# A change to a kernel

A Trainium2 kernel in raw Bass for eight cores. Each change is traced through the code before it is run; then its result is given, and at the end why.

## The inputs

From the reference program:

~~~python
D_MODEL = 1024
BATCH = 8
SEQ = 2048
DEPTH = 1
DEC_BATCH = 128
DEC_SEQ = 8
PAST_LEN = 16384
PAGE_SIZE = 128
D_A = D_MODEL
D_B = D_MODEL
K_A = 3
K_B = 31
PLE_DIM = 256
EPS = 1e-6
LN_EPS = 1e-5
SPLITS = [D_A, 2 * D_A, 3 * D_A, 4 * D_A,
          4 * D_A + D_B, 4 * D_A + 2 * D_B, 4 * D_A + 3 * D_B,
          4 * D_A + 3 * D_B + D_MODEL]
D_IN = 4 * D_A + 3 * D_B + 2 * D_MODEL
kernel_name = "hybrid_shortconv_conformer_conv_decoder_step"
def setup_inputs(seed: int = 0) -> dict:
    key = jax.random.key(seed)
    ks = jax.random.split(key, 24)
    f32 = jnp.float32
    def nrm(k, shape, scale):
        return jax.random.normal(k, shape, f32) * scale
    return {
        "x_prompt": nrm(ks[0], (BATCH, SEQ, D_MODEL), 1.0),
        "x_sample": nrm(ks[1], (DEC_BATCH, DEC_SEQ, D_MODEL), 1.0),
        "state_conv_a": nrm(ks[2], (DEPTH, DEC_BATCH, K_A - 1, D_A), 1.0),
        "state_conv_b": nrm(ks[3], (DEPTH, DEC_BATCH, K_B - 1, D_B), 0.5),
        "p_prompt": nrm(ks[4], (DEPTH, BATCH, SEQ, PLE_DIM), 1.0),
        "p_sample": nrm(ks[5], (DEPTH, DEC_BATCH, DEC_SEQ, PLE_DIM), 1.0),
        "g_mix": 1.0 + nrm(ks[6], (DEPTH, D_MODEL), 0.02),
        "w_in": nrm(ks[7], (DEPTH, D_MODEL, D_IN), D_MODEL ** -0.5),
        "w_conv_a": nrm(ks[8], (DEPTH, K_A, D_A), K_A ** -0.5),
        "w_out_a": nrm(ks[9], (DEPTH, D_A, D_MODEL), D_A ** -0.5),
        "w_conv_b": nrm(ks[10], (DEPTH, K_B, D_B), K_B ** -0.5),
        "b_conv_b": nrm(ks[11], (DEPTH, D_B), 0.02),
        "ln_g": 1.0 + nrm(ks[12], (DEPTH, D_B), 0.02),
        "ln_b": nrm(ks[13], (DEPTH, D_B), 0.02),
        "w_out_b": nrm(ks[14], (DEPTH, D_B, D_MODEL), D_B ** -0.5),
        "w_o": nrm(ks[15], (DEPTH, D_MODEL, D_MODEL), D_MODEL ** -0.5),
        "w_pe": nrm(ks[16], (DEPTH, PLE_DIM, D_MODEL), PLE_DIM ** -0.5),
        "g_ple": 1.0 + nrm(ks[17], (DEPTH, D_MODEL), 0.02),
        "w_pg": nrm(ks[18], (DEPTH, D_MODEL, D_MODEL), D_MODEL ** -0.5),
        "g_final": 1.0 + nrm(ks[19], (D_MODEL,), 0.02),
    }
~~~

## The kernel

This version passes the check below. Parts that the changes do not touch are left out, as marked.

~~~python
import contextlib
import numpy as np
import concourse.bass as bass
import concourse.mybir as mybir
from concourse.bass_utils import run_bass_kernel_spmd
F32 = mybir.dt.float32
BF16 = mybir.dt.bfloat16
AF = mybir.ActivationFunctionType
ALU = mybir.AluOpType
D = 1024
NCH = 8
EPS = 1e-6
LN_EPS = 1e-5
NTOK = 2176
NTB = 1152
# ... lines 16 to 19 left out
BLOCKS = [
# ... lines 21 to 25 left out
WP = HV + NP
WS = 19 * 16
# ... lines 28 to 30 left out
RP, RS = 8 * WP, 8 * WS
SEXT0 = 6 * D
HMAX = NTB // 2
# ... lines 34 to 47 left out
class Block:
    def __init__(self, bi):
        blk = BLOCKS[bi]
        self.bi, self.row0, self.wb, self.pb = bi, blk["row0"], blk["wb"], blk["pb"]
# ... lines 52 to 57 left out
        self.nt = self.N // 128
        self.tiles = [self.row0 + 128 * i for i in range(self.nt)]
# ... lines 60 to 63 left out
    def scols(self, a):
        return a[:, :, self.pb:self.wb]
# ... lines 66 to 81 left out
class Queue:
    def __init__(self, e, sems, tally, done):
        self.e, self.sems, self.tally, self.done, self.seen = e, sems, tally, done, {}
    def wait_ge(self, *steps):
        for step in steps:
            if step is not None:
                sem, n = self.tally.value(step)
                if self.seen.get(sem, 0) < n:
                    self.seen[sem] = n
                    self.e.wait_ge(self.sems[sem], n)
    def inc(self, *steps):
        self.tally.mark(self.done, 1, steps)
        return self.sems[self.done], 1
    def landed(self, sem, *steps):
        self.tally.mark(sem, 16, steps)
        return self.sems[sem], 16
# ... lines 98 to 110 left out
class Steps:
    def __init__(self, q, tally):
        self.q, self.tally, self.left, self.used = q, tally, {}, []
    def nothing(self, *a, **k):
# ... lines 115 to 121 stand in the diff
    norm = norm_silu = silu_z = yb_mul = gate_tanh = merge = merge_sum = nothing
    out_proj = out_res = out_turn = emb = emb_act = emb_act_half = emb_add = final_scale = last_add = last_scale = state_out = nothing
def walk(v):
    left, weights = v.left, v.tally.weights
    blocks = [Block(i) for i in range(len(BLOCKS))]
    count = dict(unit=0, stat=0, pair=0, tmp=0, wdif=0)
    pairs = [0, 1, 2, 3]
    def new(what):
        count[what] += 1
        return count[what] - 1
# ... lines 132 to 145 left out
    def wuse(nm, j, c0=0):
        t = len(v.used)
        v.used.append((nm, c0, j))
        if weights:
            if t >= ring["nl"]:
                pump(NRING)
            assert t < ring["nl"] and weights[t] == (nm, c0, j)
# ... lines 153 to 160 left out
    for b in blocks:
        nxt = [] if b.last else blocks[b.bi + 1].tiles
        XU += nxt[0:2]
        for i in range(b.nt):
            XU.append(b.tiles[i])
            XU += nxt[i + 1:i + 2] if i else []
    XB = len(XU) - blocks[1].nt
# ... lines 168 to 186 left out
    def stat(src, after, half=False, sink=None):
# ... lines 188 to 200 left out
    def do_block(B):
        bi, U, nt, last = B.bi, B.U, B.nt, B.last
        nxt = [] if last else blocks[bi + 1].tiles
# ... lines 204 to 209 left out
        def product8(un, t, u, sis=(0, 1), src="u"):
            for si in sis:
                v.product(B, un, t, src, u, si)
        def proj(t, u, src="u"):
# ... lines 214 to 247 left out
        def conv(j):
# ... lines 249 to 252 left out
            te, to = talloc(), talloc()
# ... lines 254 to 350 left out
        def seven(key, keep, evac, fill, mid, order=(1, 0)):
# ... lines 352 to 404 left out
        def short_pair(j, filler):
# ... lines 406 to 428 left out
            def mid(end):
                short_taps(j, 0, taps[0])
# ... lines 431 to 554 left out
        def gates(br, c0, ja, jb, *parts, mids=()):
# ... lines 556 to 560 left out
            def mid(end):
                for _ in range(len(todo) if end else 1):
                    if todo:
                        todo.pop(0)()
            tg[br, ja], tg[br, jb] = seven_gates(c0, ja, jb, step, mid)
# ... lines 566 to 579 stand in the diff
            edge = ti in (0, nt - 1)
# ... lines 581 to 595 stand in the diff
            be, bg = palloc(), palloc()
            if ti < nt - 1:
                be, bg = bg, be
# ... lines 599 to 607 left out
            left["u2", ti % 2] = (("mm", bg[0], 1),)
            embs[ti] = be
        def emb_add(ti):
            v.emb_add(B, ti, embs[ti])
            emptied(embs[ti], ("E1", bi, ti))
            if not (last and ti == nt - 2):
# ... lines 614 to 617 left out
        if bi == 0:
# ... lines 619 to 632 left out
            def turn(i, b):
                v.turn(i, b)
                left["ps", b] = (("uT", 0, i),)
# ... lines 636 to 799 left out
        for i, j in enumerate(BORDER):
# ... lines 801 to 810 left out
            if i == 5:
                left["xs", 0] = left["xs", 1] = (*left["us", bi], ("mg", bi, "a", 6, U - 1))
            if i in (0, 5):
                xload((XB if last else 0) + 2 + 2 * (i // 4))
            if i == 1:
                for k in range(2):
                    v.last_weight(B, "wpe", k)
                if nxt:
                    v.load_gfin()
                v.gate_weight_load(B, 7)
            if i == 2:
                v.load_p(B)
            if i == 3 and nxt:
                gm = [t for t in pool if t[1] != own[-1][1]][0]
                pool.remove(gm)
                v.load_gmix(B, gm)
            for k in {3: (0, 1), 4: (2, 3), 5: (4, 5, 6)}.get(i, ()):
                v.gate_weight_load(B, k)
            if i == 6 and nxt:
                k = xuse(nxt[0])
                s = stat(("xs", xslot(k)), [("x", k)], sink=0)
                v.scale_next(k, xslot(k), s, 0, gm)
                xdone(k, ("xn", 0))
            if i == 7 and nxt:
                k = xuse(nxt[1])
                pre[1] = k, stat(("xs", xslot(k)), [("x", k)], sink=1)
            if bi == 1 and i == 2:
# ... lines 838 to 845 stand in the diff
        out_res(1, *got)
        for t in range(nt):
            if t == nt - 1:
                out_turn(t)
# ... lines 850 to 863 stand in the diff
                pre[t + 2] = k, stat(("xs", xslot(k)), [("x", k)])
        if last:
            v.state_out()
            c = new("stat")
            new("stat")
            v.last_add(B, nt - 1, embs[nt - 1], c)
            final(nt - 2)
            v.last_scale(B, nt - 1, c)
        else:
            emb_add(nt - 1)
            final(nt - 1)
    for B in blocks:
# ... lines 876 to 878 left out
    left[key] = left.get(key, ()) + left.get(("tmp", i), ())
def emit(nc, tally):
    def din(name, shape):
        return nc.dram_tensor(name, shape, F32, kind="ExternalInput").ap()
    def dout(name, shape):
        return nc.dram_tensor(name, shape, F32, kind="ExternalOutput").ap()
# ... lines 885 to 903 left out
    vd = [nc.dram_tensor(f"vd{i}", [NCH, 2, 128, WP], BF16).ap() for i in range(2)]
    lnd = [nc.dram_tensor(f"lnd{i}", [2, Block(i).N], F32).ap() for i in range(2)]
    wpgd = nc.dram_tensor("wpgd", [NCH, 128, D], BF16).ap()
    vsd = nc.dram_tensor("vsd", [NCH, 2, 128, WS], BF16).ap()
    with contextlib.ExitStack() as st:
        def sb(name, shape, dt):
            return st.enter_context(nc.sbuf_tensor("t_" + name, shape, dt))
        idb = sb("idb", [128, 128], BF16)
# ... lines 912 to 918 left out
        uT = sb("uT", [128, NCH, NTB], BF16)
# ... lines 920 to 925 left out
        R = [regb[:, RP * i:RP * (i + 1)] for i in range(2)]
        Rs = [regb[:, 2 * RP + RS * i:2 * RP + RS * (i + 1)] for i in range(2)]
# ... lines 928 to 936 left out
        vts = [vta[:, 4 * WP + 2 * WS * i:4 * WP + 2 * WS * (i + 1)].rearrange("p (s w) -> p s w", s=2)
# ... lines 938 to 945 left out
        xn, xb = [[mis[:, 2 * D * q + D * i:2 * D * q + D * i + D] for i in range(2)] for q in range(2)]
        xo = [xn[0], xn[1], xb[0], xb[1]]
        u2Ts = [mis[:, 4 * D + D * i:4 * D + D * i + D].rearrange("p (k t) -> p k t", t=128) for i in range(2)]
# ... lines 949 to 952 left out
        pgo = [t[:, 12 * HMAX:12 * HMAX + D] for t in (xsb, mis)]
# ... lines 954 to 963 left out
        ps = st.enter_context(nc.psum_tensor("ps", [128, 8, 512], F32))
        psb = ps.bitcast(BF16)
        sem = {nm: st.enter_context(nc.semaphore(nm)) for nm in SEMAPHORES}
        def pp(B, un):
            return ps[:, un[1]:un[1] + 2, 0:B.wb]
# ... lines 969 to 973 left out
        def tile_half(B, t, h, s):
            return tile(B, t)[:, B.n * h + B.wb * s:B.n * h + B.wb * s + B.wb]
        def us(B):
            return [(mis if q < 3 else xsb)[:, 4 * B.n * (q % 3):4 * B.n * (q % 3 + 1)].rearrange(
                "p (k t) -> p k t", k=4) for q in range(4)]
        def quarter(B, kp):
# ... lines 980 to 985 stand in the diff
            return a.rearrange("p (h m) -> p h m", h=2)
        def gate_in(pg, k):
# ... lines 988 to 991 left out
        ntiles = [Block(0).nt, Block(1).nt]
        class Tensor(Steps):
# ... lines 994 to 997 left out
            def turn(self, i, b):
                q = self.q
                q.wait_ge("idb", ("xo", i), *self.left.get(("ps", b), ()))
                for k in range(NCH):
                    mm = q.e.transpose(out=psb[:, b, k * 128:(k + 1) * 128], in_=xo[i % 4][:, k * 128:(k + 1) * 128],
                                       identity=idb[:])
                mm.then_inc(*q.inc(("turned", i)))
            def product(self, B, un, t, src, u, si, part=None):
                q, b = self.q, un[1] + si
                ks = range(NCH) if part is None else range(4 * part, 4 * part + 4)
                c0 = B.uw * u + B.wb * si
                of = {"u": uT, "ya": yaT, "yb": cbufb}[src]
                q.wait_ge(("w", t))
# ... lines 1011 to 1017 stand in the diff
                    mm = q.e.matmul(ps[:, b, 0:B.wb], lhsT=ring[t % NRING][:, 128 * k:128 * k + 128],
                                    rhs=of[:, k, c0:c0 + B.wb], start=(k == 0), stop=(k == NCH - 1))
                if ks[-1] == NCH - 1:
                    mm.then_inc(*q.inc(("mm", un[0], si)))
            def conv(self, B, j, t, parts):
                q, w_ = self.q, ring[t % NRING]
                sizes = [(NP, WP, 4, R[j % 2]), (64, WS, 64, Rs[j % 2])]
                q.wait_ge(("w", t), ("R", B.bi, j))
                if B.sw:
                    q.wait_ge(("Rs", B.bi, j))
                for i_, (un, (w, wr, hop, src)) in enumerate(zip(parts, sizes)):
                    for r in range(2):
                        q.wait_ge(*self.left.get(("ps", un[1] + r), ()))
                        for i in range(4):
                            for g in range(4):
                                wc = ((2 * g + r) * 4 + i) * 32
                                c0 = wr * (2 * g + r) + hop * i
                                mm = q.e.matmul(ps[32 * g:32 * g + 32, un[1] + r, 0:w], lhsT=w_[:, wc:wc + 32],
                                                rhs=src[:, c0:c0 + w], start=(i == 0), stop=(i == 3),
# ... lines 1037 to 1039 left out
            def layer_stats(self, B, un, lt):
                q, w = self.q, B.N // 4
                for i, (src, nm) in enumerate(((accs, "accs"), (accq, "accq"))):
                    q.wait_ge("onesf", (nm, B.bi, 7, 0), (nm, B.bi, 7, 1), *self.left.get(("ps", un[1] + i), ()))
# ... lines 1044 to 1048 left out
            def seven(self, B, at, p, b, wsrc, usrc, s, first):
                q, bi, wb = self.q, B.bi, B.wb
                c0 = wb * s
# ... lines 1052 to 1056 left out
                else:
                    w = dif[wsrc[0]][wsrc[1]][wsrc[2]]
                    q.wait_ge(("gw", *at[:-1], (0, 1, 3)[wsrc[2]]))
# ... lines 1060 to 1066 stand in the diff
                if first:
                    q.wait_ge(*self.left.get(("ps", b), ()))
                elif p in (3, 4):
# ... lines 1070 to 1074 left out
                for k in range(4):
                    mm = q.e.matmul(ps[:, b, 0:wb], lhsT=w[:, 128 * k:128 * k + 128], rhs=src[:, k],
                                    start=first and k == 0, stop=k == 3, skip_group_check=True)
                mm.then_inc(*q.inc(("p", *at, p)))
            def out_proj(self, B, ti, un, kh):
                q = self.q
                for k, h in kh:
                    if k == BORDER[0]:
                        q.wait_ge(*self.left.get(("ps", un[1] + h), ()))
                    q.wait_ge(("m", B.bi, k, B.U - 1), ("wo", B.bi, k))
                    mm = q.e.matmul(ps[:, un[1] + h, :], lhsT=yaT[:, k, 128 * ti:128 * ti + 128],
                                    rhs=wo_t[:, k, 512 * h:512 * h + 512],
# ... lines 1087 to 1103 stand in the diff
                        if k == 0:
                            q.wait_ge(*self.left.get(("ps", be[1] + h), ()))
                        q.wait_ge(("wpe", B.bi, k))
                        mm = q.e.matmul(ps[:, be[1] + h, :], lhsT=pT[:, k, 128 * ti:128 * ti + 128],
                                        rhs=wpe_t[:, k, 512 * h:512 * h + 512], start=(k == 0), stop=(k == 1))
                        if k == 1:
                            mm.then_inc(*q.inc(("mm", be[0], h)))
                for k, h in [(k, h) for h in range(2) for k in range(NCH)] if split else \
# ... lines 1112 to 1118 stand in the diff
                        mm.then_inc(*q.inc(("mm", bg[0], h)))
        class Scalar(Steps):
            def begin(self):
                q = self.q
                q.e.dma_start(out=vecs[:], in_=vecs_d).then_inc(*q.landed("vecs", "vecs"))
                q.wait_ge("mhalf")
                q.e.activation(out=ssq[:, 63:64], in_=mhalf[:], func=AF.Square)
            def stat(self, k, src, after, half, sink):
                q = self.q
                of = {"x0": x0, "xs": xsh, "A": Abuf, "B": Bbuf}[src[0]][src[1]]
                to = junk if sink is None else xn[sink]
                q.wait_ge(*after, *(self.left.get("junk", ()) if sink is None else ()))
                if sink is not None:
                    q.wait_ge(*self.left.get(("us", 0), ()))
                q.e.activation(out=h2(to), in_=of, func=AF.Square, accum_out=ssq[:, k:k + 1]).then_inc(*q.inc(("sq", k)))
            def scale_x0(self, i, k, act):
                q = self.q
                if act:
                    q.wait_ge(("x0", i), ("rsd", k), ("turned", i - 4))
                    q.e.activation(out=h2(xo[i % 4]), in_=x0[i], func=AF.Copy, scale=rsd[:, k:k + 1]) \
# ... lines 1139 to 1144 left out
            def conv_out(self, B, j, parts, te, to):
                q = self.q
                for i, un in enumerate(parts):
# ... lines 1148 to 1152 left out
                    q.wait_ge(*self.left.get(("tmp", to), ()))
                    q.e.activation(out=cols(B.ph(tmp_at(B, to))), in_=first, func=AF.Identity, scale=vcol(V_MB),
                                   bias=vcol(V_BCONVS, j)).then_inc(*q.inc(("to", B.bi, j, i)))
            def square_sum(self, B, j, p, t):
# ... lines 1157 to 1163 left out
                to = tmp_at(B, t) if type(t) is int else tile(B, t)
                q.wait_ge(*self.left.get(("tmp", t) if type(t) is int else t[0:2], ()))
                q.e.activation(out=to[:, 0:B.n], in_=cbuf[:, j, r0:r0 + B.n], func=AF.Square) \
                    .then_inc(*q.inc(("cc", B.bi, j, p)))
            def layer_stats(self, B, un, lt):
# ... lines 1169 to 1172 left out
                q.e.activation(out=tm, in_=ps[:, un[1], 0:w], func=AF.Copy, scale=-1.0 / D).then_inc(*q.inc(("ln.m", bi)))
# ... lines 1174 to 1179 left out
            def short_s(self, B, j, u, bh, bc, t):
                q = self.q
                q.wait_ge(("mm", bh[0], 1), *self.left.get(("tmp", t), ()))
                q.e.activation(out=B.two(tmp_at(B, t)), in_=pp(B, bh), func=AF.Copy).then_inc(*q.inc(("sh", B.bi, j, u)))
            def short_tap0(self, B, j, t):
                q = self.q
                q.wait_ge(("sx", B.bi, j), ("s", B.bi, j, 0), *self.left.get(("tmp", t), ()))
                q.e.activation(out=B.two(tmp_at(B, t)), in_=sext[:, :, 0:NP], func=AF.Copy, scale=vcol(V_WCA, 3 * j)) \
# ... lines 1188 to 1192 left out
            def seven_copy(self, B, at, n, to, b):
                q = self.q
                if to[0] == "ps":
                    out = ps[:, to[1], 0:B.wb]
                    q.wait_ge(("p", *at, 1 if n == 1 else 5))
                    q.wait_ge(*(self.left.get(to, ()) if n == 1 else [("ev", *at, 0, 0)]))
                else:
                    out, buf = quarter(B, to)
                    q.wait_ge(("p", *at, 2), *self.left.get(buf, ()))
                q.e.activation(out=out, in_=ps[:, b, 0:B.wb], func=AF.Copy).then_inc(*q.inc(("cp", *at, n)))
            def seven_gate(self, B, at, w, h, s, t, src, step):
                q, out = self.q, tile_half(B, t, h, s)
                q.wait_ge(step, *self.left.get(t[0:2], ()))
                q.e.activation(out=out, in_=out if src is None else ps[:, src, 0:B.wb], func=AF.Tanh, scale=0.5) \
                    .then_inc(*q.inc(("ev", *at, w, h)))
            def seven_silu(self, B, at, h, tz, src, step):
                q = self.q
                q.wait_ge(step, *self.left.get(("tmp", tz), ()))
                q.e.activation(out=tmp_at(B, tz)[:, B.n * h:B.n * h + B.n], in_=ps[:, src, 0:B.wb], func=AF.Silu) \
# ... lines 1212 to 1227 left out
            def gate_weight_scale(self, k):
                q = self.q
                q.wait_ge("vecs", ("pgs", k), ("keep", 0, 7))
                if k >= 2:
                    q.wait_ge(("pgd", k - 2))
                q.e.activation(out=pgo[k % 2], in_=gate_in(PG, k), func=AF.Copy, scale=vcol(V_GPLE, k)) \
                    .then_inc(*q.inc(("pgm", k)))
            def out_res(self, B, ti, un, k, slot, edge):
                q, sl = self.q, ti % 2
                q.wait_ge(*self.left.get(("xb", sl), ()))
                for h in ((0, 1), (1, 2)) if edge else ((0, 2),):
# ... lines 1239 to 1250 stand in the diff
                q.e.activation(out=Bbuf[sl], in_=ps[:, bg[1]:bg[1] + 2, :], func=AF.Tanh, scale=rsd[:, k:k + 1]) \
                    .then_inc(*q.inc(("G", B.bi, ti)))
            def emb_act_half(self, B, ti, h, bg, k):
# ... lines 1254 to 1263 left out
            def last_scale(self, B, ti, c):
                q, Bt, row0 = self.q, Bbuf[ti % 2], B.tiles[ti]
                q.wait_ge(("lg", 1), ("lr",))
                q.e.activation(out=Bt[:, 1], in_=Bt[:, 1], func=AF.Copy, scale=rsd[:, c:c + 1]).then_inc(*q.inc(("ly", 1)))
                q.wait_ge(("ly", 1))
                q.e.dma_start(out=y_d[row0:row0 + 128, 512:1024], in_=Bt[:, 1]).then_inc(*q.landed("yl1", ("yl", 1)))
        class Vector(Steps):
# ... lines 1271 to 1287 left out
            def turn(self, i, b):
                q = self.q
                q.wait_ge("vecs", ("turned", i))
                q.e.tensor_tensor(out=uT[:, :, 128 * i:128 * i + 128],
                                  in0=psb[:, b, :].rearrange("p (k t) -> p k t", t=128),
                                  in1=vecs[:, V_GMIX:V_GMIX + 8].unsqueeze(2).to_broadcast([128, NCH, 128]),
                                  op=ALU.mult).then_inc(*q.inc(("uT", 0, i)))
            def glu(self, B, j, u, bv, bg, t):
# ... lines 1296 to 1298 left out
                if gj >= 2:
                    q.wait_ge(("vd", gj - 2))
                    if gj - 2 < NCH:
                        q.wait_ge(("vdh", gj - 2))
                    if B.sw:
                        q.wait_ge(("vsd", gj - 2))
# ... lines 1305 to 1322 left out
            def conv_out(self, B, j, parts, te, to):
                q, bi = self.q, B.bi
                for i, un in enumerate(parts):
# ... lines 1326 to 1331 left out
                    q.wait_ge(("to", bi, j, i))
# ... lines 1333 to 1335 left out
                q.e.stream_shuffle(cbuf[:, j, B.n:B.N], tmp_at(B, to)[:, 0:B.n], SWAP).then_inc(*q.inc(("c", bi, j)))
# ... lines 1337 to 1367 left out
            def short_taps(self, B, j, u, t, has0):
# ... lines 1369 to 1377 left out
                for i, (cols, prev, cur) in enumerate(parts):
# ... lines 1379 to 1399 left out
                q.e.tensor_tensor(out=tz, in0=pp(B, bb), in1=tz, op=ALU.mult).then_inc(*q.inc(("z", B.bi, j, u)))
            def half_sums(self, B, k):
                q, n, us_ = self.q, B.n, us(B)
# ... lines 1403 to 1409 stand in the diff
            def weight_sums(self, B, key, ta, tb, d):
                q = self.q
# ... lines 1412 to 1415 left out
                if d[0] == "wd":
                    q.wait_ge(*[("vd", 8 * B.bi + i) for i in (6, 7)], *[("vdh", i) for i in (6, 7) if not B.bi])
# ... lines 1418 to 1424 left out
            def seven_plus(self, B, at, n, to, b, kp):
                q, wb = self.q, B.wb
                v22 = quarter(B, kp)[0]
                q.wait_ge(("p", *at, 3), ("cp", *at, 2)) if n == 1 else q.wait_ge(("cp", *at, 3))
                q.e.tensor_tensor(out=ps[:, to[1], 0:wb] if n == 1 else v22, in0=ps[:, b, 0:wb], in1=v22, op=ALU.add) \
                    .then_inc(*q.inc(("pl", *at, n)))
            def seven_mul(self, B, at, h, tz, tv, src, step):
# ... lines 1432 to 1434 left out
                q.e.tensor_tensor(out=a, in0=tmp_at(B, tv)[:, 0:B.n] if src is None else ps[:, src, 0:B.wb], in1=a,
# ... lines 1436 to 1459 left out
                    .then_inc(*q.inc(("m", B.bi, j, u)))
            def scale_next(self, k, slot, s, ti, gm):
# ... lines 1462 to 1468 stand in the diff
            def out_res(self, B, ti, un, k, slot, edge):
                q, sl = self.q, ti % 2
                q.wait_ge(("x", k))
                if ti >= 2:
                    q.wait_ge(("E", B.bi, ti - 2))
                for h in ((0, 1), (1, 2)) if edge else ((0, 2),):
                    q.wait_ge(("mm", un[0], h[1] - 1))
# ... lines 1476 to 1487 stand in the diff
                q.e.scalar_tensor_tensor(out=Bbuf[sl], in0=Bbuf[sl], scalar=1.0, in1=ps[:, be[1]:be[1] + 2, :],
                                         op0=ALU.add, op1=ALU.mult).then_inc(*q.inc(("E1", B.bi, ti)))
# ... lines 1490 to 1513 left out
        class Pool(Steps):
            def identity(self):
                q = self.q
                q.wait_ge("onesf")
                q.e.affine_select(out=idb[:], in_=onesf[:], pattern=[[1, 128]], compare_op=ALU.is_equal, fill=0.0,
                                  base=0, channel_multiplier=-1).then_inc(*q.inc("idb"))
            def load_weight(self, t, key):
                q, k = self.q, t % NRING
                nm, c0, j = key
                src = w_in[c0 * NCH + j, :, :] if nm == "in" else {"oa": w_oa, "ob": w_ob, "cv": w_cv}[nm][j, :, :]
                q.wait_ge(*self.left.get(("ring", k), ()))
                q.e.dma_start(out=ring[k][:, :], in_=src).then_inc(*q.landed(f"ring{k}", ("w", t)))
# ... lines 1526 to 1533 left out
            def sample_hist(self, j):
                q = self.q
                if j >= 2:
                    q.wait_ge(("vsd", j - 2))
                q.e.dma_start(out=vts[j % 2][:, :, 0:240], in_=sb_d[128 * j:128 * j + 128, :, :]) \
                    .then_inc(*q.landed(f"vts{j % 2}", ("vtsh", j)))
# ... lines 1540 to 1562 left out
            def short_keep(self, B, j):
                q = self.q
                sk = skeep[:, j, :].rearrange("p (s w) -> p s w", s=2)
                to = sk[:, :, 0:1] if B.last else halo_s[:, j, :].unsqueeze(2)
# ... lines 1567 to 1571 left out
            def last_weight(self, B, nm, k):
                q = self.q
                to, src = {"wo": (wo_t, w_o), "wpe": (wpe_t, w_pe)}[nm]
                q.wait_ge(("yb", B.bi, k, B.U - 1) if nm == "wo" else ("m", B.bi, 0, B.U - 1))
                q.e.dma_start(out=to[:, k, :], in_=src[128 * k:128 * k + 128, :]) \
                    .then_inc(*q.landed(f"{nm}{k}", (nm, B.bi, k)))
            def load_p(self, B):
                q = self.q
                q.wait_ge(("m", B.bi, 1, B.U - 1))
                q.e.dma_start(out=pT[:, :, 0:B.N], in_=pT_d[:, :, B.row0:B.row0 + B.N].rearrange("q p t -> p q t")) \
                    .then_inc(*q.landed("pT", ("pT", B.bi)))
            def drain(self):
                self.q.e.drain()
# ... lines 1585 to 1595 left out
        class Sync(Steps):
            def x0_in(self, i):
                q = self.q
                sem_ = f"x0_{i}" if i < NXS + 4 else "xs0"
                q.e.dma_start(out=x0[i], in_=h2(x_d[128 * i:128 * i + 128, :])).then_inc(*q.landed(sem_, ("x0", i)))
            def begin(self):
# ... lines 1602 to 1605 left out
                q.e.dma_start(out=hista[:], in_=sa_d).then_inc(*q.landed("hista", "hista"))
# ... lines 1607 to 1609 left out
            def load_x(self, u, slot, row):
                q = self.q
                q.wait_ge(*self.left.get(("xs", slot), ()))
                q.e.dma_start(out=xs[slot], in_=x_d[row:row + 128, :]).then_inc(*q.landed(f"xs{slot}", ("x", u)))
            def glu_out(self, B, j):
# ... lines 1615 to 1617 left out
                q.e.dma_start(out=vd[bi][j, :, :, h0:].rearrange("s p w -> p s w"), in_=vtf[v][:, :, h0:]) \
                    .then_inc(*q.landed(f"vd{v}", ("vd", gj)))
                if not B.last:
                    q.e.dma_start(out=vd[bi + 1][j, :, :, 0:HV].rearrange("s p w -> p s w"), in_=vt[v][:, :, NP - HV:]) \
                        .then_inc(*q.landed(f"vdh{v}", ("vdh", gj)))
                if B.sw:
                    q.wait_ge(("vt2", j))
                    q.e.dma_start(out=vsd[j].rearrange("s p w -> p s w"), in_=vts[v][:]) \
                        .then_inc(*q.landed(f"vsd{v}", ("vsd", gj)))
                q.wait_ge(("vk", gj))
                q.e.dma_start(out=(vs_d if B.sw else vk_d)[128 * j:128 * j + 128, :, :],
                              in_=vkeeps[j % 3][:, :, 0:64 if B.sw else 15]).then_inc(*q.landed(f"vk{j % 3}", ("ko", gj)))
                q.wait_ge(("vd", gj), *self.left.get(("R", v), ()))
                if bi:
                    q.wait_ge(("vdh", j))
                q.e.dma_start(out=R[v][:, 0:RP - 4], in_=shifted(vd[bi][j], WP, 1, 1, RP - 4)) \
                    .then_inc(*q.landed(f"R{v}", ("R", bi, j)))
                if B.sw:
                    q.wait_ge(("vsd", gj))
                    q.e.dma_start(out=Rs[v][:, 0:RS - 48], in_=shifted(vsd[j], WS, 0, 16, RS - 48)) \
                        .then_inc(*q.landed(f"Rs{v}", ("Rs", bi, j)))
            def layer_spread(self, B, lt):
                q, w, bi = self.q, B.N // 4, B.bi
                q.wait_ge(("ln.x", bi))
                q.e.dma_start(out=lnd[bi].rearrange("q (g w) -> g q w", g=4),
                              in_=tile(B, lt)[0:128:32, 2 * w:4 * w].rearrange("p (q w) -> p q w", q=2)) \
                    .then_inc(*q.landed("lnw", ("lnw", bi)))
                q.wait_ge(("lnw", bi))
                for u in range(B.U):
                    for i, dst in enumerate((accs, accq)):
                        q.e.dma_start(out=B.rng(dst, u),
                                      in_=lnd[bi][i:i + 1, B.uw * u:B.uw * u + B.uw].to_broadcast([128, B.uw])) \
                            .then_inc(*q.landed(f"ln{i}{u}", ("ln", bi, u, i)))
            def gate_weight_in(self, k):
# ... lines 1652 to 1656 left out
                q.e.dma_start(out=gate_in(PG, k), in_=w_pg[128 * k:128 * k + 128, :]) \
                    .then_inc(*q.landed(f"pgs{k % 2}", ("pgs", k)))
            def gate_weight_scale(self, k):
                q = self.q
                q.wait_ge(("pgm", k))
                q.e.dma_start(out=wpgd[k], in_=pgo[k % 2]).then_inc(*q.landed(f"pgo{k % 2}", ("pgd", k)))
            def gate_weight_load(self, B, k):
# ... lines 1664 to 1667 left out
                q.e.dma_start(out=wpg_t[:, k, :], in_=wpgd[k]).then_inc(*q.landed(f"wpg{k}", ("wpg", B.bi, k)))
            def load_gfin(self):
                q = self.q
                q.wait_ge(("pgm", 6))
                q.e.dma_start(out=gfin[:], in_=gfin_d).then_inc(*q.landed("gfin", "gfin"))
            def load_gmix(self, B, gm):
# ... lines 1674 to 1688 stand in the diff
                q.e.dma_start(out=h2(y_d[row0:row0 + 128, :]), in_=Bbuf[ti % 2]) \
                    .then_inc(*q.landed(f"y{ti % 2}", ("y", B.bi, ti)))
            def carry_state(self):
                q = self.q
                q.e.dma_start(out=hist_d[:, 0:480], in_=sb_d.rearrange("c s w -> c (s w)")).then_inc(*q.landed("hist", "hist"))
            def state_out(self):
                q = self.q
                q.wait_ge(("keep", 0, 7), ("keep", 1, 7))
                q.e.dma_start(out=sk_d, in_=skeep[:]).then_inc(*q.landed("sk", "sk"))
            def last_scale(self, B, ti, c):
                q, row0 = self.q, B.tiles[ti]
                q.wait_ge(("lg", 0))
                q.e.dma_start(out=y_d[row0:row0 + 128, 0:512], in_=Bbuf[ti % 2][:, 0]).then_inc(*q.landed("yl0", ("yl", 0)))
            def end(self):
                n0, n1 = ntiles
                self.q.wait_ge(("yl", 0), ("yl", 1), "sk", "hist", *[("ko", 8 + j) for j in range(5, 8)],
# ... lines 1705 to 1708 left out
            walk(Tensor(Queue(e, sem, tally, "pe_done"), tally))
# ... lines 1710 to 1714 left out
            walk(Vector(Queue(e, sem, tally, "dve_done"), tally))
# ... lines 1716 to 1720 left out
            sp = Sync(Queue(e, sem, tally, "sp_done"), tally)
            walk(sp)
            sp.end()
# ... lines 1724 to 1730 stand in the diff
           g_mix, w_in, w_conv_a, w_out_a, w_conv_b, b_conv_b, ln_g, ln_b,
           w_out_b, w_o, w_pe, g_ple, w_pg, g_final):
    f = lambda a: np.ascontiguousarray(np.asarray(a, dtype=np.float32))
# ... lines 1734 to 1755 left out
    for ph in range(2):
        for s in range(4):
            for i in range(4):
                for g in range(8):
                    for half in range(2):
                        tap = 8 * i + 2 * s + ph - (half ^ (g & 1))
                        if 0 <= tap < 31:
                            for j in range(NCH):
                                c0 = 128 * j + 16 * g
                                cv[j, ph, ci, s, g, i, half, ci] = wcb[tap, c0:c0 + 16]
# ... lines 1766 to 1797 left out
    R = res.results
# ... lines 1799 to 1814 left out
~~~

## The check

Each version is built for the chip and then run in the instruction-level simulator with its race detector on. The run must end, and the outputs must be finite and agree with the reference within bounds. A version can fail by a data race, a semaphore race, a deadlock, NaN or inf, wrong values, a read of memory that it has not written, or a refusal by the build. The simulator fills memory that was never written with NaN and refuses most reads of bytes that still belong to an earlier tile.

## Change 1, to the kernel above

~~~diff
--- before.py
+++ after.py
@@ -115,7 +115,7 @@
         pass
     begin = identity = load_x0 = fill = stat = scale_x0 = turn = load_weight = load_x = sample_hist = nothing
     last_weight = gate_weight_in = gate_weight_scale = gate_weight_load = nothing
-    scale_next = transpose_next = load_gmix = load_gfin = load_p = carry_state = drain = nothing
+    scale_next = load_gmix = load_gfin = load_p = carry_state = drain = nothing
     product = glu = glu_out = conv = conv_out = square_sum = layer_stats = layer_spread = nothing
     short_in = short_s = short_tap0 = short_taps = short_gate = short_keep = branch_z = nothing
     half_sums = weight_sums = seven = seven_copy = seven_plus = seven_gate = seven_silu = seven_mul = nothing
@@ -566,14 +566,17 @@
             ready[br, ja] = ready[br, jb] = "ev", bi, c0, ja, U - 1, 0, 1
             rest()
             touch(*(q[:1] if nq > 1 else []), 1, 0, q[(nq - 1) % 2])
-        def out_proj(ti):
+        def out_proj(ti, mid=None):
             un = palloc()
             k = xuse(B.tiles[ti])
             edge = ti in (0, nt - 1)
             kh = [(k_, h) for h in range(2) for k_ in BORDER[:-1]] + [(BORDER[-1], h) for h in range(2)] \
                 if ti == 0 else [(k_, h) for h in range(2) for k_ in BORDER] if edge else \
                 [(k_, h) for k_ in BORDER for h in range(2)]
-            v.out_proj(B, ti, un, kh)
+            v.out_proj(B, ti, un, kh[0:8])
+            if mid:
+                mid()
+            v.out_proj(B, ti, un, kh[8:])
             return un, k
         rs2, rs3 = {}, {}
         def out_res(ti, un, k):
@@ -581,15 +584,13 @@
             v.out_res(B, ti, un, k, xslot(k), edge)
             emptied(un, ("A", bi, ti))
             xdone(k, ("A", bi, ti))
-            if not edge:
-                v.transpose_next(B, "u2", ti, None)
-                left["xb", ti % 2] = (("u2T", bi, ti),)
             rs2[ti] = stat(("A", ti % 2), [("A", bi, ti)], half=True)
         def out_turn(ti):
             un = palloc()
-            v.out_turn(B, ti, un)
-            left["ps", un[1]] = (("u2h", bi, ti, 0),)
-            left["ps", un[1] + 1] = (("u2h", bi, ti, 1),)
+            more = ti < len(nxt)
+            v.out_turn(B, ti, un, more)
+            for h in range(2):
+                left["ps", un[1] + h] = (("uTh", 1, ti, h) if more else ("u2h", bi, ti, h),)
             left["xb", ti % 2] = (("turned2", bi, ti, 1),)
         embs = {}
         def emb(ti, split=False):
@@ -838,8 +839,6 @@
                 v.carry_state()
             if i == 5 and last:
                 v.drain()
-        if nxt:
-            v.transpose_next(B, "uT", 0, blocks[1])
         out_res(0, *out_proj(0))
         got = out_proj(1)
         out_turn(0)
@@ -850,14 +849,13 @@
             if t > 0:
                 emb_add(t - 1)
             if 0 < t < nt - 1:
-                out_res(t + 1, *out_proj(t + 1))
+                out_res(t + 1, *out_proj(t + 1, lambda: out_turn(t)))
             if t > 0 and not (last and t == nt - 1):
                 final(t - 1)
             if t + 1 < len(nxt):
                 k, s = pre.pop(t + 1)
                 v.scale_next(k, xslot(k), s, t + 1, gm)
                 xdone(k, ("xn", t + 1))
-                v.transpose_next(B, "uT", t + 1, blocks[1])
             emb(t, split=last and t == nt - 1)
             if t + 2 < len(nxt):
                 k = xuse(nxt[t + 2])
@@ -980,6 +978,8 @@
             if kp[0] == "pool":
                 return tile_half(B, *kp[1:]), kp[1][0:2]
             return tmp_at(B, kp[1])[:, 0:B.n], kp
+        def uT_in(bi, *tiles):
+            return [("uTh", 1, i, h) for i in range(*tiles) for h in range(2)] if bi else [("uT", 0, i) for i in range(*tiles)]
         def vcol(off, j=0):
             return vecs[:, off + j:off + j + 1]
         def h2(a):
@@ -1011,7 +1011,7 @@
                 if ks[0] == 0:
                     q.wait_ge(*self.left.get(("ps", b), ()))
                 if src == "u":
-                    q.wait_ge(*[("uT", B.bi, i) for i in range(c0 // 128, (c0 + B.wb + 127) // 128)])
+                    q.wait_ge(*uT_in(B.bi, c0 // 128, (c0 + B.wb + 127) // 128))
                 for k in ks:
                     if src != "u":
                         q.wait_ge((src, B.bi, k, u if src == "ya" else B.U - 1))
@@ -1060,7 +1060,7 @@
                 if usrc[0] == "u":
                     k0, c0 = usrc[1], c0 + B.n * usrc[2]
                     src = uT[:, k0:k0 + 4, c0:c0 + wb]
-                    q.wait_ge(*[("uT", bi, i) for i in range(c0 // 128, (c0 + wb + 127) // 128)])
+                    q.wait_ge(*uT_in(bi, c0 // 128, (c0 + wb + 127) // 128))
                 else:
                     src = us(B)[usrc[1]][:, :, c0:c0 + wb]
                     q.wait_ge(("us", bi, usrc[1]))
@@ -1087,17 +1087,19 @@
                                     start=(k == BORDER[0]), stop=(k == BORDER[-1]))
                     if k == BORDER[-1]:
                         mm.then_inc(*q.inc(("mm", un[0], h)))
-            def out_turn(self, B, ti, un):
+            def out_turn(self, B, ti, un, more):
                 q = self.q
                 for h in range(2):
                     q.wait_ge("idb", ("xb", B.bi, ti, h), *self.left.get(("ps", un[1] + h), ()))
-                    for k in range(4 * h, 4 * h + 4):
-                        mm = q.e.transpose(out=psb[:, un[1] + h, (k % 4) * 128:(k % 4 + 1) * 128],
-                                           in_=xb[ti % 2][:, k * 128:(k + 1) * 128], identity=idb[:])
-                    mm.then_inc(*q.inc(("turned2", B.bi, ti, h)))
+                    if more:
+                        q.wait_ge(("xn", ti))
+                    for i, src in enumerate((xb[ti % 2], xn[ti % 2])[0:1 + more]):
+                        for k in range(4):
+                            mm = q.e.transpose(out=psb[:, un[1] + h, 512 * i + 128 * k:512 * i + 128 * k + 128],
+                                               in_=src[:, 512 * h + 128 * k:512 * h + 128 * k + 128], identity=idb[:])
+                    mm.then_inc(*q.inc(("turned2", B.bi, ti, h), *([("turnx", ti)] if more and h else [])))
             def emb(self, B, ti, be, bg, split):
                 q, sl = self.q, ti % 2
-                edge = ti in (0, B.nt - 1)
                 q.wait_ge(("pT", B.bi))
                 for k in range(2):
                     for h in range(2):
@@ -1112,7 +1114,7 @@
                         [(k, h) for k in range(NCH) for h in range(2)]:
                     if k == 0:
                         q.wait_ge(*self.left.get(("ps", bg[1] + h), ()))
-                    q.wait_ge(("u2h", B.bi, ti, k // 4) if edge else ("u2T", B.bi, ti), ("wpg", B.bi, k))
+                    q.wait_ge(("u2h", B.bi, ti, k // 4), ("wpg", B.bi, k))
                     mm = q.e.matmul(ps[:, bg[1] + h, :], lhsT=u2Ts[sl][:, k, :], rhs=wpg_t[:, k, 512 * h:512 * h + 512],
                                     start=(k == 0), stop=(k == NCH - 1))
                     if k == NCH - 1:
@@ -1239,12 +1241,16 @@
                     q.wait_ge(("A", B.bi, ti) if h[1] == 2 else ("A0", B.bi, ti))
                     q.e.activation(out=h2(xb[sl])[:, h[0]:h[1]], in_=Abuf[sl][:, h[0]:h[1]], func=AF.Copy) \
                         .then_inc(*q.inc(*[("xb", B.bi, ti, i) for i in range(*h)]))
-            def out_turn(self, B, ti, un):
+            def out_turn(self, B, ti, un, more):
                 q = self.q
                 q.wait_ge(("turned2", B.bi, ti, 1), *self.left.get(("u2", ti % 2), ()))
                 q.e.activation(out=u2Ts[ti % 2][:, 4:8, :],
                                in_=psb[:, un[1] + 1, 0:512].rearrange("p (k t) -> p k t", t=128), func=AF.Copy) \
                     .then_inc(*q.inc(("u2h", B.bi, ti, 1)))
+                if more:
+                    q.e.activation(out=uT[:, 4:8, 128 * ti:128 * ti + 128],
+                                   in_=psb[:, un[1] + 1, 512:1024].rearrange("p (k t) -> p k t", t=128), func=AF.Copy) \
+                        .then_inc(*q.inc(("uTh", 1, ti, 1)))
             def emb_act(self, B, ti, bg, k):
                 q, sl = self.q, ti % 2
                 q.wait_ge(("mm", bg[0], 1), ("rsd", k), *self.left.get(("B", sl), ()))
@@ -1403,7 +1409,7 @@
                 u11, u12, u21, u22 = uT[:, 0:4, 0:n], uT[:, 4:8, 0:n], uT[:, 0:4, n:B.N], uT[:, 4:8, n:B.N]
                 o, a, b, op = [(us_[0], u21, u22, ALU.add), (us_[1], us_[0], u11, ALU.subtract),
                                (us_[2], u12, us_[1], ALU.subtract), (us_[3], u11, u21, ALU.subtract)][k]
-                q.wait_ge(*[("uT", B.bi, i) for i in range(B.nt)], *self.left.get(("us", 1 - B.bi), ()))
+                q.wait_ge(*uT_in(B.bi, B.nt), *self.left.get(("us", 1 - B.bi), ()))
                 if k in (1, 2):
                     q.wait_ge(("us", B.bi, k - 1))
                 q.e.tensor_tensor(out=o, in0=a, in1=b, op=op).then_inc(*q.inc(("us", B.bi, k)))
@@ -1462,7 +1468,7 @@
                 q = self.q
                 q.wait_ge(("x", k), ("rsd", s), "gmix")
                 if ti >= 2:
-                    q.wait_ge(("uT", 1, ti - 2))
+                    q.wait_ge(("turnx", ti - 2))
                 q.e.scalar_tensor_tensor(out=xn[ti % 2], in0=xs[slot], scalar=rsd[:, s:s + 1],
                                          in1=tile(Block(0), gm)[:, 0:D], op0=ALU.mult, op1=ALU.mult) \
                     .then_inc(*q.inc(("xn", ti)))
@@ -1476,12 +1482,16 @@
                     q.e.scalar_tensor_tensor(out=Abuf[sl][:, h[0]:h[1]], in0=ps[:, un[1] + h[0]:un[1] + h[1], :],
                                              scalar=0.5, in1=xsh[slot][:, h[0]:h[1]], op0=ALU.mult, op1=ALU.add) \
                         .then_inc(*q.inc(("A" if h[1] == 2 else "A0", B.bi, ti)))
-            def out_turn(self, B, ti, un):
+            def out_turn(self, B, ti, un, more):
                 q = self.q
                 q.wait_ge(("turned2", B.bi, ti, 0), *self.left.get(("u2", ti % 2), ()))
                 q.e.tensor_copy(out=u2Ts[ti % 2][:, 0:4, :],
                                 in_=psb[:, un[1], 0:512].rearrange("p (k t) -> p k t", t=128)) \
                     .then_inc(*q.inc(("u2h", B.bi, ti, 0)))
+                if more:
+                    q.e.tensor_copy(out=uT[:, 0:4, 128 * ti:128 * ti + 128],
+                                    in_=psb[:, un[1], 512:1024].rearrange("p (k t) -> p k t", t=128)) \
+                        .then_inc(*q.inc(("uTh", 1, ti, 0)))
             def emb_add(self, B, ti, be):
                 q, sl = self.q, ti % 2
                 q.wait_ge(("mm", be[0], 1), ("G", B.bi, ti))
@@ -1674,15 +1684,6 @@
                 q = self.q
                 q.wait_ge(*self.left.get(gm[0:2], ()))
                 q.e.dma_start(out=tile(B, gm)[:, 0:D], in_=gmix_d).then_inc(*q.landed("gmix", "gmix"))
-            def transpose_next(self, B, what, ti, to):
-                q, i = self.q, ti % 2
-                if what == "uT":
-                    q.wait_ge(("xn", ti))
-                    q.e.dma_start_transpose(out=uT[:, :, 128 * ti:128 * ti + 128], in_=xn[i]) \
-                        .then_inc(*q.landed(f"tr{i}", ("uT", 1, ti)))
-                else:
-                    q.wait_ge(("xb", B.bi, ti, 1), *self.left.get(("u2", i), ()))
-                    q.e.dma_start_transpose(out=u2Ts[i][:], in_=xb[i]).then_inc(*q.landed(f"u2{i}", ("u2T", B.bi, ti)))
             def final_scale(self, B, ti, k):
                 q, row0 = self.q, B.tiles[ti]
                 q.wait_ge(("D", B.bi, ti))
@@ -1724,7 +1725,7 @@
 SEMAPHORES = ["pe_done", "act_done", "dve_done", "pool_done", "vecs", "hista", "lnw", "gfin", "gmix", "pT", "sk",
               "hist"] + [f"ring{i}" for i in range(NRING)] + [f"xs{i}" for i in range(NXS)] + \
     [f"{nm}{i}" for nm in ("x0_", "wo", "wpg") for i in range(8)] + [f"vk{i}" for i in range(3)] + \
-    [f"{nm}{i}" for nm in ("vts", "wpe", "pgs", "pgo", "ln0", "ln1", "vd", "vdh", "vsd", "R", "Rs", "tr", "u2", "y", "yl")
+    [f"{nm}{i}" for nm in ("vts", "wpe", "pgs", "pgo", "ln0", "ln1", "vd", "vdh", "vsd", "R", "Rs", "y", "yl")
      for i in range(2)]
 _CACHE = {}
 def kernel(x_prompt, x_sample, state_conv_a, state_conv_b, p_prompt, p_sample,
~~~

### Trace

1. Hunks in order.
 - `Steps`: the no-op name `transpose_next` goes.
 - `out_proj(ti, mid)`: the 16 `kh` pairs are issued as `kh[0:8]`, then `mid()`, then `kh[8:]`.
 - `out_res`: no transpose call for non-edge tiles, and no `left["xb"]` there.
 - `out_turn`: `more = ti < len(nxt)`; `left["ps"]` becomes `uTh` or `u2h`.
 - Main loop: initial `transpose_next` gone; `out_turn(t)` now runs inside `out_proj(t+1)`; the later `transpose_next` gone.
 - `uT_in`: new helper for the `uTh`/`uT` step names, used in `product`, `seven` and `half_sums`.
 - Tensor `out_turn`: four more transposes per bank, of `xn`; step `turnx`. Tensor `emb`: always waits on `u2h`.
 - Scalar and Vector `out_turn`: a second evacuation into `uT`. `scale_next`: waits on `turnx`.
 - Sync `transpose_next` and semaphores `tr0`, `tr1`, `u20`, `u21` removed.

2. Tile counts. Does `more` cover every tile of block 1? `NTOK` is 2176, so 17 tiles, with at most `NTB` = 1152, or 9 tiles, per block. One block has 9 and the other 8. `sample_hist` waits on `("vsd", j - 2)` while `glu_out` marks `("vsd", gj)` under `B.sw`; as `vdh` waits use `gj - 2 < NCH`, `gj` counts across blocks, so the sample block is block 0. `conv` has two banks of `NP` prompt columns in either block, plus two of 64 sample columns. Thus block 0 has 9 tiles and block 1 has 8. `more` is true for ti 0..7 and false for 8: exactly the eight tiles that `uT_in(1, 8)` names.

3. Is each `out_turn` called once? ti 0 is called before the loop. Trips t = 1..7 of block 0 meet `0 < t < nt - 1` and call `out_turn(t)` through the lambda, immediately, so `t` is current. Trip 8 calls `out_turn(8)` directly. Block 1: 0, then 1..6, then 7. `emb(t)` comes later in the same trip, so `("u2h", bi, t, k // 4)` exists for all tiles.

4. Is `xn` ready, and free when rewritten? `scale_next` for tile 0 runs at `i == 6`; tile t+1 runs in trip t. PE `out_turn(0)` needs `("xn", 0)`; `out_turn(1)` in trip 1 needs `xn` 1 from trip 0; `out_turn(7)` needs the one from trip 6. Each is earlier in the walk. The rewrite: trip 1 writes tile 2 into `xn[0]`, waiting `("turnx", 0)`; trip 6 writes tile 7 into `xn[1]`, waiting `("turnx", 5)`. `turnx` is put on the h = 1 increment, after both halves' reads of `xn`, and PE matmuls complete in program order (the Trainium skill, TensorE page). Closed by `q.wait_ge(("turnx", ti - 2))`.

5. Bank layout. `psb` is `ps` bitcast to bf16, so a bank has 1024 columns. Writes go to `512 * i + 128 * k`, last 896..1023; in bounds. Do eight transposes in one bank destroy each other? A bf16 transpose clears the bank's bits, not its data, and never accumulates; its pairs here are aligned 4-byte words (the Trainium skill, PSUM page). All eight land whole. The next matmul group in that bank opens with `start=`, over all the columns it reads.

6. Bank collision within the call. `mm.then_inc` stands after both `src` loops, so `turned2` h = 0 fires after the eighth transpose of that bank. Vector then reads bank `un[1]` while PE writes `un[1] + 1`; Scalar reads only `un[1] + 1` after `turned2` h = 1. No bank is shared between engines.

7. Bank reuse by the next owner. The body of `palloc` is left out; `pairs = [0, 1, 2, 3]` with steps kept in `left` suggests four pairs in turn. Assuming rotation, out_proj 0 and 1 and out_turn 0 take a, b, c; `emb(0)` takes d and a, with `be` = a after the swap. Trip 1: out_proj(2) on b after `("A", 0, 1)`, out_turn(1) on c after `uTh` of tile 0, `emb(1)` on d and a. Pair a's last reader E1(0) is recorded by `emb_add(0)` at the head of trip 1. Trip 8: out_turn on b after A(8), then c and d. Is the recorded step the last reader? With `more`, each engine reads for `u2h` first and for `uTh` second, on one FIFO engine counter, so `uTh` covers both.

8. Split accumulation. out_proj(t+1) holds its pair open while PE transposes into another. The zero region is one bank, and the two pairs differ, so the open sums survive. `kh[8:]` still contains both `BORDER[-1]` entries, or the split h order leaves one in each part (edge tile 8); every pair is issued once, start on `BORDER[0]` and stop on `BORDER[-1]`.

9. Writing `uT` over block 0's data: can readers of block 0 be pending? PE readers are products and sevens, all before `out_proj(0)` in PE order, and PE signals completion in order; `turned2` follows them. Vector reads `uT` in `half_sums`, and Scalar's write to `uT[:, 4:8]` has no direct wait on it. The chain is `us` to PE's `("us", bi, ...)` wait to seven matmuls to `turned2`. That closes it.

10. `xb` and `u2Ts`. Scalar `out_res(t+1)` in trip t waits `left["xb"]` = `("turned2", bi, t-1, 1)`, set in trip t-1. The removed `u2T` record was the old form of the same thing. `u2Ts[t % 2]` is rewritten after `left["u2"]`, the `("mm", bg[0], 1)` of emb(t-2); both evacuating engines wait on it.

11. `us` of block 1 overlays `xn`, `xb` and `u2Ts` in `mis`. Vector's `half_sums` waits all sixteen `uTh` steps, so `xn` is consumed; Vector's own `emb_add(8)` waited G(8), which waited the last embedding matmul, after every `xb` transpose and `u2Ts` read. Ordered.

12. Deadlock. PE now stalls on `xn`, formerly a DMA's wait. `xn(t)` needs `x`, `rsd`, `gmix` and, from t = 2, `turnx` of t-2, each issued earlier in the walk; after a block's first loads, x slots are freed by earlier `A` or `xn`. Within the call PE waits only on older `left` steps, and Vector and Scalar wait on PE. Every printed wait points backward in the walk, so no cycle forms.

13. Values and legality. The 128 PSUM columns from `512 + 128 * k` of bank h hold `xn[t, 512h + 128k + p]`, stored at `uT[p, 4h + k, t]`, as `lhsT` chunk 4h + k expects. `gmix` is already multiplied in `scale_next`, so the plain copies are right. Vector and Scalar may read bf16 PSUM, and the output is SBUF.

14. Leftover names. The printed users of `("uT", 1, ...)`, `u2T`, `tr` and `u2` semaphores are all changed; `("u2", ...)` in `left` is a key, not a semaphore. The dropped `edge` in Tensor `emb` has no printed use left. Lines left out could hold another name; nothing printed shows one.

15. Weighing: no fault was found. The riskiest access is Scalar's write of `uT[:, 4:8]` over the previous block's data, closed by `("turned2", B.bi, ti, 1)` and in-order PE completion. The remaining risk is the unseen `palloc`. The forecast is a pass.

Verdict before the run: it passes the check (chance of passing: 87 in 100).

### Result

The version passed the check. It also gave the right result on a Trainium2 chip.

## Why change 1 passed

A near version failed with a data race:

~~~text
PsumBankConflict: PSUM bank conflict (core 0): DVE READ(ps) and the earlier PE WRITE(ps) both use PSUM bank 0, partitions 0-31, and nothing orders them: the earlier instruction is PE instruction #3442 and engine DVE is only synchronized with PE instructions through #3438.
Prior Instruction I-3859 :  PE Matmult out=[dt.bfloat16@ps_set+896:[[8192, 128], [1, 128]]] in=[dt.bfloat16@t_idb_set:[[128, 128], [1, 128]], dt.bfloat16@t_mis_set+2944:[[8196, 128], [1, 128]]] start_tensor_calc=True stop_tensor_calc=True is_transpose=True tile_size=(128, 128) tile_position=(0, 0)  update:S[pe_done]++1
[cut]
~~~

From that version to this one (the hunks that bear on the fault; 6 others are left out):

~~~diff
--- before.py
+++ after.py
@@ -588,9 +588,8 @@
         def out_turn(ti):
             un = palloc()
-            v.out_turn(B, ti, un)
-            left["ps", un[1]] = ("u2h", bi, ti, 0), ("u2h", bi, ti, 1)
-            if ti < len(nxt):
-                v.turn_next(ti, un)
-                left["ps", un[1] + 1] = (("uT", 1, ti),)
+            more = ti < len(nxt)
+            v.out_turn(B, ti, un, more)
+            for h in range(2):
+                left["ps", un[1] + h] = (("uTh", 1, ti, h) if more else ("u2h", bi, ti, h),)
             left["xb", ti % 2] = (("turned2", bi, ti, 1),)
         embs = {}
@@ -1087,19 +1088,15 @@
                     if k == BORDER[-1]:
                         mm.then_inc(*q.inc(("mm", un[0], h)))
-            def out_turn(self, B, ti, un):
+            def out_turn(self, B, ti, un, more):
                 q = self.q
                 for h in range(2):
-                    q.wait_ge("idb", ("xb", B.bi, ti, h), *self.left.get(("ps", un[1]), ()))
-                    for k in range(4 * h, 4 * h + 4):
-                        mm = q.e.transpose(out=psb[:, un[1], k * 128:(k + 1) * 128],
-                                           in_=xb[ti % 2][:, k * 128:(k + 1) * 128], identity=idb[:])
-                    mm.then_inc(*q.inc(("turned2", B.bi, ti, h)))
-            def turn_next(self, ti, un):
-                q = self.q
-                q.wait_ge("idb", ("xn", ti), *self.left.get(("ps", un[1] + 1), ()))
-                for k in range(8):
-                    mm = q.e.transpose(out=psb[:, un[1] + 1, k * 128:(k + 1) * 128],
-                                       in_=xn[ti % 2][:, k * 128:(k + 1) * 128], identity=idb[:])
-                mm.then_inc(*q.inc(("turnx", ti)))
+                    q.wait_ge("idb", ("xb", B.bi, ti, h), *self.left.get(("ps", un[1] + h), ()))
+                    if more:
+                        q.wait_ge(("xn", ti))
+                    for i, src in enumerate((xb[ti % 2], xn[ti % 2])[0:1 + more]):
+                        for k in range(4):
+                            mm = q.e.transpose(out=psb[:, un[1] + h, 512 * i + 128 * k:512 * i + 128 * k + 128],
+                                               in_=src[:, 512 * h + 128 * k:512 * h + 128 * k + 128], identity=idb[:])
+                    mm.then_inc(*q.inc(("turned2", B.bi, ti, h), *([("turnx", ti)] if more and h else [])))
             def emb(self, B, ti, be, bg, split):
                 q, sl = self.q, ti % 2
@@ -1245,16 +1242,14 @@
                     q.e.activation(out=h2(xb[sl])[:, h[0]:h[1]], in_=Abuf[sl][:, h[0]:h[1]], func=AF.Copy) \
                         .then_inc(*q.inc(*[("xb", B.bi, ti, i) for i in range(*h)]))
-            def out_turn(self, B, ti, un):
+            def out_turn(self, B, ti, un, more):
                 q = self.q
                 q.wait_ge(("turned2", B.bi, ti, 1), *self.left.get(("u2", ti % 2), ()))
                 q.e.activation(out=u2Ts[ti % 2][:, 4:8, :],
-                               in_=psb[:, un[1], 512:1024].rearrange("p (k t) -> p k t", t=128), func=AF.Copy) \
+                               in_=psb[:, un[1] + 1, 0:512].rearrange("p (k t) -> p k t", t=128), func=AF.Copy) \
                     .then_inc(*q.inc(("u2h", B.bi, ti, 1)))
-            def turn_next(self, ti, un):
-                q = self.q
-                q.wait_ge(("turnx", ti))
-                q.e.activation(out=uT[:, :, 128 * ti:128 * ti + 128],
-                               in_=psb[:, un[1] + 1, :].rearrange("p (k t) -> p k t", t=128), func=AF.Copy) \
-                    .then_inc(*q.inc(("uT", 1, ti)))
+                if more:
+                    q.e.activation(out=uT[:, 4:8, 128 * ti:128 * ti + 128],
+                                   in_=psb[:, un[1] + 1, 512:1024].rearrange("p (k t) -> p k t", t=128), func=AF.Copy) \
+                        .then_inc(*q.inc(("uTh", 1, ti, 1)))
             def emb_act(self, B, ti, bg, k):
                 q, sl = self.q, ti % 2
@@ -1494,4 +1489,8 @@
                                 in_=psb[:, un[1], 0:512].rearrange("p (k t) -> p k t", t=128)) \
                     .then_inc(*q.inc(("u2h", B.bi, ti, 0)))
+                if more:
+                    q.e.tensor_copy(out=uT[:, 0:4, 128 * ti:128 * ti + 128],
+                                    in_=psb[:, un[1], 512:1024].rearrange("p (k t) -> p k t", t=128)) \
+                        .then_inc(*q.inc(("uTh", 1, ti, 0)))
             def emb_add(self, B, ti, be):
                 q, sl = self.q, ti % 2
~~~

The easiest break was a PSUM bank shared by PE and Vector during `out_turn`. The new code gives each half its own bank, `psb[:, un[1] + h, ...]`. It puts `mm.then_inc(*q.inc(("turned2", B.bi, ti, h), ...))` after both `src` loops, so the signal follows the last of up to eight transposes in that bank. Vector then reads only `un[1]` while PE fills `un[1] + 1`, and Scalar reads the second bank after `turned2` h = 1.

The near version put both halves in `psb[:, un[1], ...]` but signalled h = 0 after four transposes. Vector, woken by `("turned2", B.bi, ti, 0)`, read columns 0:512 while PE could still be writing k = 4..7 into the same bank. The message fits: the write at `ps_set+896` is column 7 * 128 of bank 0. Its source `t_mis_set+2944` is 2048 + 896, which is `xb[0]` at k = 7. PE #3442 is four past #3438, the four transposes of h = 1. Disjoint columns did not help.

The deciding rule, that engines must be ordered by bank and quadrant, is in the message and in the Trainium skill's PSUM page.

The trace in hindsight. The forecast was right, and step 6 decided it: `turned2` h = 0 fires after every write to its bank. Step 15 ranked the `uT` overwrite as riskiest; the near run broke at the bank instead.

Step 12 is false where it says "PE waits only on older `left` steps": PE also waits on `"idb"`, `("xb", B.bi, ti, h)` and `("xn", ti)`. All are produced by earlier work, so its conclusion stands. Step 10's "set in trip t-1" is false for t = 1: that record comes from `out_turn(0)`, which runs before the loop; it is still earlier in the walk, so the ordering holds.

The rotation in step 7 and the distinct pairs in step 8 rest on the left-out `palloc`. Step 2 infers the block order, since the body of `BLOCKS` is left out. The pass settles, for the simulator, the doubts over bank reuse, left-out names and deadlock; the separate chip run gave the right result.

To carry over. When several transposes share a PSUM bank, check that the signal releasing a Vector or Scalar reader comes after the last PE write to that whole bank and quadrant, not only to the columns read.
